# A change to a kernel

A Trainium2 kernel in raw Bass. Each change is traced through the code before it is run; then its result is given, and at the end why.

## The inputs

From the reference program:

~~~python
D_MODEL = 1024
BATCH = 1
SEQ = 512
DEPTH = 2
N_HEADS = 16
N_KV_HEADS = 2
HEAD_DIM = 64
GROUP = N_HEADS // N_KV_HEADS
ROT_DIM = HEAD_DIM // 4
ROPE_THETA = 500000.0
WINDOW = 128
BLOCK = 128
CONV_CH = D_MODEL // 2
CONV_WIDTH = 31
D_FF = -(-(8 * D_MODEL) // (3 * 256)) * 256
EPS = 1e-6
Q_W = N_HEADS * HEAD_DIM
KV_W = N_KV_HEADS * HEAD_DIM
IN_W = Q_W + 2 * KV_W + 2 * CONV_CH + 2 * D_MODEL
SPLITS = tuple(int(s) for s in np.cumsum([Q_W, KV_W, KV_W, CONV_CH, CONV_CH, D_MODEL])[:])
DEPTH_2 = 1
EXPAND = 2
D_MIX = EXPAND * D_MODEL
D_SSD = D_MIX // 2
D_SB = D_MIX - D_SSD
N_SSD_HEADS = D_SSD // HEAD_DIM
N_SB_HEADS = D_SB // HEAD_DIM
SSD_GROUPS = 2
SSD_STATE = 128
CONV_WIDTH_2 = 4
D_CONV = D_SSD + 2 * SSD_GROUPS * SSD_STATE
SSD_CHUNK = 128
SB_BLOCK = 128
D_FF_2 = -(-8 * D_MODEL // (3 * 256)) * 256
N_MOD = 6
IN_SPLITS = [int(s) for s in np.cumsum([D_SSD, D_CONV, N_SSD_HEADS, D_SB, D_SB])]
D_IN_PROJ = IN_SPLITS[-1] + D_SB
def setup_inputs(seed=0):
    out = dict(first_inputs(seed))
    for name, value in second_inputs(seed + 1).items():
        if name != "x":
            out[name + "_2"] = value
    return out
def setup_inputs(seed=0):
    import zlib
    import numpy as np
    out = dict(_drawn_inputs(seed))
    spreads = {}
    factors = {'norm_mix': 4.391,
     'q_norm': 8.0,
     'k_norm': 8.0,
     'sinks': 8.0,
     'conv_b': 2.93,
     'conv_ln_g': 5.027,
     'conv_ln_b': 5.571,
     'norm_ffn': 2.827,
     'b_ada_2': 5.878,
     'norm1_w_2': 8.0,
     'conv_b_2': 64.0,
     'd_skip_2': 200.0,
     'ssd_norm_w_2': 173.07,
     'q_norm_w_2': 80.627,
     'k_norm_w_2': 86.918,
     'norm2_w_2': 22.727}
    for name, (base, spread) in spreads.items():
        noise = np.random.default_rng([zlib.crc32(name.encode()), seed]).standard_normal(out[name].shape)
        drawn = base * np.exp(spread * noise) if base else spread * noise
        out[name] = __import__('jax').numpy.asarray(drawn.astype(out[name].dtype))
    for name, factor in factors.items():
        out[name] = (out[name] * factor).astype(out[name].dtype)
    return out
~~~

## The kernel

This version passes the check below. Parts that the changes do not touch are left out, as marked.

~~~python
import concourse.bass as bass
from concourse import mybir
from contextlib import ExitStack
F32, F32R, BF16, I32 = mybir.dt.float32, mybir.dt.float32r, mybir.dt.bfloat16, mybir.dt.int32
ACT, ALU = mybir.ActivationFunctionType, mybir.AluOpType
AX = mybir.AxisListType
P, T, D = 128, 512, 1024
HALF = T // 2
KT = D // P
BLK = T // P
DEPTH = 2
HD, NH = 64, 16
# ... lines 13 to 23 left out
    at, out = 0, {}
# ... lines 25 to 37 left out
def build(nc, x_t, stream, ffn, ada, params, consts, masks, out_t):
    ctx = ExitStack()
    with ctx:
        def sb(name, shape, dt=F32, on=ctx):
            return on.enter_context(nc.sbuf_tensor(name, shape, dt))
        def stage(name):
            return ctx.enter_context(nc.semaphore(name))
# ... lines 45 to 52 left out
        hh, hl = sb("hh", [P, KT, T], F32R), sb("hl", [P, KT, T], F32R)
# ... lines 54 to 88 left out
            cl = sb("cl", [P, CT, T], F32R, region)
        with ExitStack() as region:
            ah, al = sb("ah", [P, FT * T], F32R, region), sb("al", [P, FT * T], F32R, region)
        with ExitStack() as region:
            act_full = sb("act_full", [P, FT, T], F32, region)
            set_h, set_l = sb("set_h", [P, 4, 3 * HALF], F32R, region), sb("set_l", [P, 4, 3 * HALF], F32R, region)
# ... lines 95 to 101 stand in the diff
                ah_01, al_01 = sb("ah_01", [P, 2, T], F32R, splits), sb("al_01", [P, 2, T], F32R, splits)
        with ExitStack() as region:
            xc = sb("xc", [P, XT, T], F32, region)
            xg = sb("xg", [P, BLK, D], F32, region)
            z = sb("z", [P, KT, T], F32, region)
            cb = sb("cb", [P, 2, T], F32, region)
            carried = sb("carried", [P, 3, D], F32, region)
            with ExitStack() as before_heads:
                bn = sb("bn", [P, 2, BLK, P], F32, before_heads)
                xd = sb("xd", [P, D], F32, before_heads)
# ... lines 112 to 114 left out
            sb("under_v2", [P, BLK, D], F32, region)
# ... lines 116 to 121 left out
        with ExitStack() as region:
# ... lines 123 to 126 left out
            v2 = sb("v2", [P, BLK, D], F32, region)
# ... lines 128 to 131 left out
        bank = ctx.enter_context(nc.psum_tensor("bank", [P, 8, T], F32))
# ... lines 133 to 135 left out
        SB_AT, SB_ALL, SB_FIRST = {0: 0, 1: 512, 2: 896, 3: 1152}, 1280, 896
        SB_BANK = [{j: (3 * e + min(j, 2)) * T + (2 * P if j == 3 else 0) for j in range(BLK)} for e in range(2)]
        part_at = [slice(SB_FIRST, SB_ALL), slice(0, SB_FIRST)]
# ... lines 139 to 153 left out
        hh_ready, hl_ready = stage("hh_ready"), stage("hl_ready")
        x_new = stage("x_new")
# ... lines 156 to 166 left out
        ffn_silu, ffn_act, ah_ready, al_ready = (stage(n) for n in ("ffn_silu", "ffn_act", "ah_ready", "al_ready"))
# ... lines 168 to 194 left out
        v2_copied = stage("v2_copied")
        hi_half, lo_half = stage("hi_half"), stage("lo_half")
        second_weighed = stage("second_weighed")
        lo_first = stage("lo_first")
        last_half, x_last_half, z_ready = stage("last_half"), stage("x_last_half"), stage("z_ready")
# ... lines 200 to 206 stand in the diff
            at = l * LAYER_COLS + LAYER_PARAMS[name][0] + j
            return par[:, at:at + n]
        def par_m(name, j=0, n=1, rows=P):
            at = DEPTH * LAYER_COLS + MIX_PARAMS[name][0] + j
            return par[0:rows, at:at + n]
# ... lines 212 to 233 left out
        N_PRODUCTS, N_SUMS, N_SETS = 7 * FT, 4, 12
        POOL_RESTS = 10
        ITEM_HALF = [2, 4, 5, 6, 7, 0, 1]
        S1, S3, S2, S4 = 0, 1, 2, 3
# ... lines 238 to 245 left out
        def at_sixth(p):
            return 7 * p + 3
        def at_second(p):
            return 7 * p + 4
        def at_seventh(p):
            return 7 * p + 5
# ... lines 252 to 254 left out
        def gate_raw(p):
            return raw[:, 0, :] if p % 2 else pair_raw[:, 0, :]
        def up_raw(p):
            return raw[:, 1, :] if p % 2 else pair_raw[:, 1, :]
# ... lines 259 to 265 left out
            return 4 * FT * l + 4 * p + 3
        def gate_scaled(l, p):
            return gate_second(l, p) + 1
        PAIR_LOADS = 16 * FT // 2
        LEFT, RIGHT = slice(0, HALF), slice(HALF, T)
# ... lines 271 to 276 stand in the diff
            return tmp[:, p % 2, :]
        def up_tmp(p):
            return tmp[:, 4 + p % 2, :]
        def act_split(kk):
            s = kk % 4
# ... lines 282 to 346 left out
        def _(sp):
# ... lines 348 to 385 left out
            for l in range(DEPTH):
# ... lines 387 to 402 left out
                for p in range(FT):
# ... lines 404 to 407 left out
                    else:
                        sp.wait_ge(item_lo, n0 + at_second(p - 2))
                        sp.wait_ge(mixed, s0 + N_SUMS * (p - 1))
                    sp.dma_start(gate_raw(p), ffn[l * 2 * FT + 2 * p]).then_inc(tile_in[2 * (p % 2)], 16)
# ... lines 412 to 415 left out
                    sp.dma_start(up_raw(p), ffn[l * 2 * FT + 2 * p + 1]).then_inc(tile_in[2 * (p % 2) + 1], 16)
                sp.wait_ge(mixed, s0 + N_SUMS * FT)
# ... lines 418 to 423 left out
            for t in range(KT):
                sp.wait_ge(x_new, XN + 8 + t + 1)
# ... lines 426 to 428 left out
        def _(pool):
            def rest(c, slot, raw_slot):
                pool.wait_ge(hi_ready, c + 1)
                nc.gpsimd.tensor_tensor(wl[:, slot, :], raw[:, raw_slot, :], wh[:, slot, :].bitcast(F32),
                                        ALU.subtract).then_inc(lo_ready, 1)
# ... lines 434 to 461 left out
            def step_values(l):
                pool.wait_ge(lin_free, M_LAYER * l + M_VT + 2)
                nc.gpsimd.tensor_tensor(v_step[:, 1:BLK, :], v[:, 1:BLK, :], v[:, 0:BLK - 1, :], ALU.subtract).then_inc(v_stepped, 1)
            done = 2
            pool.wait_ge(lo_ready, 2)
            for l in range(DEPTH):
# ... lines 468 to 485 left out
                def mix_up(p):
                    pool.wait_ge(tile_in[2 * (p % 2) + 1], l * PAIR_LOADS + pair_landed(p))
                    if p:
                        pool.wait_ge(mixed, s0 + N_SUMS * p)
                        pool.wait_ge(item_lo, n0 + at_fifth(p - 1))
                    nc.gpsimd.tensor_tensor(mix[:, S1, :], up_raw(p)[:, 0:T], up_raw(p)[:, T:D], ALU.add).then_inc(mixed, 1)
                def mix_firsts(p):
# ... lines 493 to 509 stand in the diff
                mix_up(0)
                mix_firsts(0)
                mix_three(0)
                mix_four(0)
                item_rest(at_first(0), gate_raw(0)[:, 0:T])
                item_rest(at_fifth(0), mix[:, S1, :])
                mix_up(1)
                item_rest(at_sixth(0), mix[:, S2, :])
                item_rest(at_second(0), gate_raw(0)[:, T:D])
                item_rest(at_seventh(0), mix[:, S3, :])
                mix_firsts(1)
                item_rest(at_first(1), gate_raw(1)[:, 0:T])
                item_rest(at_fifth(1), mix[:, S1, :])
                mix_three(1)
                item_rest(at_fourth(0), up_raw(0)[:, T:D])
                item_rest(at_third(0), mix[:, S4, :])
                item_rest(at_sixth(1), mix[:, S2, :])
# ... lines 527 to 534 left out
            def ssd_rest(t):
                pool.wait_ge(ssdh_ready, t + 1)
                nc.gpsimd.tensor_tensor(sl_[:, t, :], z[:, t, :], sh_[:, t, :].bitcast(F32), ALU.subtract).then_inc(ssdl_ready, 1)
# ... lines 538 to 543 left out
            def square_rest(i):
                item = SB + S_HEADS + i
                pool.wait_ge(sq_ready, item + 1)
                nc.gpsimd.tensor_tensor(square_lo[:, i % 2, :], tmp[:, item % 2, :], square_hi[:, i % 2, :].bitcast(F32), ALU.subtract).then_inc(square_split, 1)
# ... lines 548 to 565 left out
            def soft_rest(t, p, e):
                pool.wait_ge(soft_ready, piece(t, p, e) + 1)
                nc.gpsimd.tensor_tensor(soft_lo[:, e, part_at[p]], soft[e][:, part_at[p]], soft_hi[:, e, part_at[p]].bitcast(F32), ALU.subtract).then_inc(soft_split, 1)
# ... lines 569 to 597 left out
        def _(act):
            links = [0]
            def link(instruction):
                links[0] += 1
                instruction.then_inc(act_linked, 1)
                act.wait_ge(act_linked, links[0])
# ... lines 604 to 609 left out
            def round_slot(c, slot, raw_slot, landed, wait_used=True):
# ... lines 611 to 613 left out
                af(wh[:, slot, :], raw[:, raw_slot, :], ACT.Copy).then_inc(hi_ready, 1)
# ... lines 615 to 618 left out
            def root_of(item, dst, src, mean):
                act.wait_ge(sq_used, item)
                af(dst, src, ACT.Sqrt, bias=eps[0:src.shape[0], :], scale=mean).then_inc(root_ready, 1)
            def root_of_sum(n):
                act.wait_ge(sum_ready, n)
                af(root[:, :] if n <= N1 else bank[:, 5, :], bank[:, 4, :], ACT.Sqrt, bias=eps[:, :], scale=1.0 / D).then_inc(root_ready, 1)
            act.dma_start(par[:, 0:KT], params[:, 0:KT]).then_inc(norm_in, 16)
            def first_gained(t):
                act.wait_ge(tile_in[t // 2], 16)
                af(hh[:, t, :], x[:, t, :], ACT.Copy, scale=par_l(0, "norm_mix", t)).then_inc(hh_ready, 1)
# ... lines 629 to 632 left out
            def round_half(c, half):
                act.wait_ge(raw_in[c], 16)
                at = slice(half * T, half * T + T)
                af(wh[:, c, at], raw[:, c, at], ACT.Copy).then_inc(hi_ready if half else hi_half, 1)
# ... lines 637 to 653 left out
            for l in range(DEPTH):
                c0, m0, s0 = l * C_LAYER, l * M_LAYER, l * SQ_LAYER
                if l:
                    for t in range(KT):
                        act.wait_ge(x_new, 16 * l - 8 + t + 1)
                        af(hh[:, t, :], x[:, t, :], ACT.Copy, scale=par_l(l, "norm_mix", t)).then_inc(hh_ready, 1)
# ... lines 660 to 665 left out
                def products(i):
                    n = PRODUCTS_AT.get(i, 0)
                    for j in range(multiplied[0], multiplied[0] + n):
                        act.wait_ge(glu_ready, CT * l + 2)
                        w = par_l(l, "conv_w", TAPS + j)
                        if j == 0:
                            af(conv[:, 1, :], glu[:, 1, 0:T], ACT.Identity, bias=par_l(l, "conv_b", 1), scale=w).then_inc(tap_ready, 1)
                        else:
                            if j > 4:
                                act.wait_ge(tap_added, N_ADDS * l + j - 4)
                            af(th[:, 0, 4 + (j - 1) % 4, :], glu[:, 1, j:j + T], ACT.Copy, scale=w).then_inc(tap_ready, 1)
                    multiplied[0] += n
                for t in range(CT):
                    round_chunk(c0 + C_U + 2 * t + RW)
                    act.wait_ge(lin_free, m0 + M_U + 2 * t + 1)
                    af(tmp[:, 2 + t % 2, :], tmp[:, 2 + t % 2, :], ACT.Tanh, scale=0.5).then_inc(half_tanh, 1)
# ... lines 682 to 698 left out
                for t in range(KT):
# ... lines 700 to 703 left out
                    af(q[:, t, :], bank[:, M_Q[t] % 4, :], ACT.Copy, scale=par_l(l, "qk_gain", 1 + t)).then_inc(lin_free, 1)
# ... lines 705 to 709 left out
                af(tmp[:, QUAD_SUMS, :], bank[:, 4, :], ACT.Copy).then_inc(quads_out, 1)
# ... lines 711 to 716 left out
                def gate(g):
# ... lines 718 to 723 left out
                    af(th[:, 1 - g // 8, g % 8, :], tmp[:, 2 + g % 2, :], ACT.Tanh, scale=0.5).then_inc(gate_tanh, 1)
# ... lines 725 to 740 left out
                def merged_hi(m):
                    act.wait_ge(merged, KT * l + m + 1)
                    af(mh[:, m, :], tmp[:, 4 + m % 2, :], ACT.Copy, scale=0.5).then_inc(mh_ready, 1)
# ... lines 744 to 749 left out
                def probs_out(g):
# ... lines 751 to 753 left out
                    af(prob_t[:, g % 2, 0, :, :], bank[:, turned_bank, :].rearrange("p (a b) -> p a b", a=4), ACT.Copy).then_inc(turned_out, 1)
                def attention_out(g):
                    n, j = group(g)
                    act.wait_ge(pv_ready, 16 * l + g + 1)
                    af(q[:, 2 * j:2 * j + 2, n * P:n * P + P],
                       bank[:, 7, 0:2 * P].rearrange("p (a b) -> p a b", a=2), ACT.Copy).then_inc(pv_out, 1)
                for g in range(CO_FROM):
                    probs_out(g)
                    if g in (LN_NORM + 1, LN_NORM + 2):
                        for t in (0, 1) if g == LN_NORM + 1 else (2, 3):
                            act.wait_ge(conv_normed, CT * l + t + 1)
                            af(conv[:, t, :], conv[:, t, :], ACT.Identity, bias=par_l(l, "ln_b", t), scale=par_l(l, "ln_g", t)).then_inc(conv_scaled, 1)
                    if g in (LN_TANH, LN_TANH + 1):
                        for t in (0, 1) if g == LN_TANH else (2, 3):
                            act.wait_ge(conv_scaled, CT * l + t + 1)
                            af(tmp[:, LN_TMP[t], :], conv[:, t, :], ACT.Tanh, scale=0.5).then_inc(conv_tanh, 1)
# ... lines 770 to 779 left out
                    if g == LN_HI:
                        for t in range(CT):
                            act.wait_ge(silu_ready, CT * l + t + 1)
                            af(ch[:, t, :], conv[:, t, :], ACT.Copy, scale=0.5).then_inc(ch_ready, 1)
# ... lines 784 to 809 left out
                def item_round(n, src):
                    if n > 7:
                        act.wait_ge(product_done, n0 + n - 7)
                    af(item_of(wh, n), src, ACT.Copy).then_inc(item_hi, 1)
                def round_first(p):
                    act.wait_ge(tile_in[2 * (p % 2)], l * PAIR_LOADS + pair_landed(p))
                    item_round(at_first(p), gate_raw(p)[:, 0:T])
                def round_second(p):
                    item_round(at_second(p), gate_raw(p)[:, T:D])
                def round_fourth(p):
                    act.wait_ge(tile_in[2 * (p % 2) + 1], l * PAIR_LOADS + pair_landed(p))
                    item_round(at_fourth(p), up_raw(p)[:, T:D])
                def round_mixed(p, which, n):
                    act.wait_ge(mixed, s1 + N_SUMS * p + which + 1)
                    item_round(n, mix[:, which, :])
# ... lines 825 to 854 stand in the diff
                    if t == 5:
                        round_mixed(0, S2, at_sixth(0))
                        round_second(0)
                    if t == 6:
                        round_mixed(0, S3, at_seventh(0))
                        round_first(1)
                    if t == KT - 1:
                        round_mixed(1, S1, at_fifth(1))
                def silu(p):
                    act.wait_ge(pair_step, gate_scaled(l, p))
                    af(gate_tmp(p), gate_tmp(p), ACT.Silu).then_inc(ffn_silu, 1)
                def act_hi(kk):
# ... lines 867 to 870 left out
                    af(h[:, s, :], act_full[:, kk, :], ACT.Copy).then_inc(ah_ready, 1)
                act.wait_ge(set_lo, N_SETS * l + N_SETS - 2)
                snap(0, 0, sums_tmp(0)[:, LEFT])
                round_fourth(0)
                round_mixed(0, S4, at_third(0))
                snap(0, 1, sums_tmp(0)[:, RIGHT])
# ... lines 877 to 879 left out
                round_mixed(1, S2, at_sixth(1))
                round_second(1)
                snap(0, 2, up_tmp(0)[:, LEFT])
                round_mixed(1, S3, at_seventh(1))
                for p in range(1, FT):
                    more = p + 1 < FT
                    snap(p, 0, sums_tmp(p)[:, LEFT])
                    if more:
                        round_first(p + 1)
                        round_mixed(p + 1, S1, at_fifth(p + 1))
                        round_fourth(p)
                        round_mixed(p, S4, at_third(p))
# ... lines 892 to 932 left out
            def norm1_gain(t):
                af(norm1_gained[:, t, :], x[:, t, :], ACT.Copy, scale=mod_gain[:, 0, t:t + 1]).then_inc(gained, 1)
            def norm1_root_of(h):
                act.wait_ge(sum_ready, N1 + 1 + h)
                af(norm1_root[h], norm1_sum[h], ACT.Sqrt, bias=eps[:, :], scale=1.0 / D).then_inc(root_ready, 1)
            link(af(touched[:, :], eps[:, :], ACT.Sqrt))
            act.wait_ge(mod_ready, 2)
            for t in range(6):
                act.wait_ge(x_new, XN - 8 + t + 1)
                norm1_square(t, slice(0, T)).then_inc(sq_ready, 1)
# ... lines 943 to 948 left out
            for u in range(2 * KT):
                h, t = u // KT, u % KT
                act.wait_ge(xn_ready, u + 1)
                af(hh[:, t, half_cols[h]], norm1_shift[u % 4], ACT.Copy).then_inc(hh_ready, 1)
                if u == 0:
                    act.wait_ge(x_new, XN)
# ... lines 955 to 995 left out
            def y_root(g):
                act.wait_ge(y_summed, g + 1)
                af(bank[:, 4 + g, :], bank[:, 4 + g, :], ACT.Sqrt, bias=eps[:, :], scale=1.0 / (D // 2)).then_inc(root_ready, 1)
            for t in range(KT):
# ... lines 1000 to 1006 left out
                if t == 0:
                    for g in range(2):
                        act.wait_ge(bn_turned, g + 1)
                        af(bn[:, g, :, :].rearrange("p a b -> p (a b)"), bank[:, 4 + g, :], ACT.Copy).then_inc(bn_out, 1)
            def copy_v(t):
# ... lines 1012 to 1014 left out
                af(v_tmp[t % 2][:, :], bank[:, V_BANK[t % 2], :], ACT.Copy).then_inc(v2_copied, 1)
# ... lines 1016 to 1041 left out
            for t in range(KT):
# ... lines 1043 to 1047 left out
                af(sh_[:, t, :], z[:, t, :], ACT.Copy).then_inc(ssdh_ready, 1)
            def head_root_of(j):
                act.wait_ge(sq_used, SB + S_HEADS + j + 1)
                af(bank[:, HEAD_BANK[j], :], bank[:, HEAD_BANK[j], :], ACT.Sqrt, bias=eps[:, :], scale=1.0 / HD).then_inc(head_root, 1)
# ... lines 1052 to 1071 left out
            def weights(t, p):
                for e in range(2):
                    act.wait_ge(cum_ready, piece(t, p, e) + 1)
                    if p and e:
                        second, bank_of = slice(SB_AT[1], SB_FIRST), SB_BANK[e][1]
# ... lines 1077 to 1141 left out
        def _(dve):
            links = [0]
            tt, ts, stt = nc.vector.tensor_tensor, nc.vector.tensor_scalar, nc.vector.scalar_tensor_tensor
            roots = [0]
            def link(instruction):
                links[0] += 1
                instruction.then_inc(dve_linked, 1)
                dve.wait_ge(dve_linked, links[0])
# ... lines 1150 to 1173 left out
            for l in range(DEPTH):
                c0, m0 = l * C_LAYER, l * M_LAYER
                def gained_rest(nu, t, gain):
                    dve.wait_ge(hh_ready, 8 * nu + t + 1)
                    stt(hl[:, t, :], x[:, t, :], gain, hh[:, t, :].bitcast(F32), ALU.mult, ALU.subtract).then_inc(hl_ready, 1)
# ... lines 1179 to 1223 left out
                def taps(n):
                    for t, j in own[tapped[0]:tapped[0] + n]:
# ... lines 1226 to 1230 left out
                        if j == TAPS - 1:
                            ts(conv[:, t, :], acc, par_l(l, "conv_b", t), None, ALU.add).then_inc(conv_ready, 1)
                    tapped[0] += n
                for t in range(CT):
# ... lines 1235 to 1246 left out
                    stt(glu[:, t, TAPS - 1:], tmp[:, 2 + t % 2, :], 1.0, tmp[:, 5, :], ALU.add, ALU.mult).then_inc(glu_ready, 1)
# ... lines 1248 to 1253 left out
                for t in range(KT):
                    if t == 1:
                        invert(bank[:, 4, :], bank[:, 4, :])
                    if t == 2:
                        taps(K_TAPS)
                        dve.wait_ge(lin_free, m0 + M_KNORM)
                        stt(k[:, :], k[:, :], par_l(l, "qk_gain", 0), bank[:, 4, :], ALU.mult, ALU.mult).then_inc(lin_free, 1)
# ... lines 1261 to 1278 left out
                def maxima(g):
# ... lines 1280 to 1294 left out
                    tt(pairs_of(sink_arg[:, s, :]), of_heads(par_l(l, "sink", 0, NH)), pairs_of(neg_max[:, s, :]), ALU.add).then_inc(max_ready, 1)
# ... lines 1296 to 1309 left out
                def gate_attention(m):
                    dve.wait_ge(gate_tanh, 16 * l + m + 1)
                    stt(q[:, m, :], th[:, 1, m, :], 1.0, q[:, m, :], ALU.add, ALU.mult).then_inc(gated, 1)
                def scaled_silu(t):
                    dve.wait_ge(conv_tanh, CT * l + t + 1)
                    stt(conv[:, t, :], tmp[:, LN_TMP[t], :], 1.0, conv[:, t, :], ALU.add, ALU.mult).then_inc(silu_ready, 1)
                def out_rest(t):
                    dve.wait_ge(ch_ready, CT * l + t + 1)
                    stt(cl[:, t, :], conv[:, t, :], 0.5, ch[:, t, :].bitcast(F32), ALU.mult, ALU.subtract).then_inc(cl_ready, 1)
                def gate_conv(m, b):
# ... lines 1320 to 1324 left out
                    stt(th[:, 0, m, :], th[:, 0, m, :], 1.0, bank[:, b, :], ALU.add, ALU.mult).then_inc(co_out, 1)
# ... lines 1326 to 1332 left out
                def merged_rest(m):
                    dve.wait_ge(mh_ready, KT * l + m + 1)
                    stt(ml[:, m, :], tmp[:, 4 + m % 2, :], 0.5, mh[:, m, :].bitcast(F32), ALU.mult, ALU.subtract).then_inc(ml_ready, 1)
# ... lines 1336 to 1416 left out
                dve.wait_ge(pv_out, 16 * l + 16)
                gate_attention(KT - 2)
                merge(KT - 2)
                gate_attention(KT - 1)
                merge(KT - 1)
# ... lines 1422 to 1455 stand in the diff
                        b_rest(t - 1)
                    if 1 <= t <= 4:
                        difference(t - 1)
# ... lines 1459 to 1472 stand in the diff
                def gate_first_half(p):
                    dve.wait_ge(product_done, n0 + at_second(p))
                    dve.wait_ge(snapped, 3 * (FT * l + p) + 1)
                    if p >= 2:
                        dve.wait_ge(ffn_act, FT * l + p - 1)
                    else:
                        dve.wait_ge(sq_used, l * SQ_LAYER + SQ_FFN + KT)
                    tt(gate_tmp(p)[:, LEFT], sums_tmp(p)[:, LEFT], bank[:, PAIR_BANKS[p % 2][1], LEFT], ALU.add).then_inc(pair_step, 1)
                def up_second_half(p):
                    dve.wait_ge(product_done, n0 + at_seventh(p))
                    dve.wait_ge(snapped, 3 * (FT * l + p) + 3)
                    dve.wait_ge(set_lo, set0 + N_SETS)
                    tt(up_tmp(p)[:, RIGHT], up_tmp(p)[:, LEFT], bank[:, PAIR_BANKS[p % 2][2], LEFT], ALU.add).then_inc(pair_step, 1)
                def gate_second_half(p):
                    dve.wait_ge(product_done, n0 + at_third(p))
                    tt(gate_tmp(p)[:, RIGHT], sums_tmp(p)[:, RIGHT], bank[:, PAIR_BANKS[p % 2][2], LEFT], ALU.add).then_inc(pair_step, 1)
                    dve.wait_ge(pair_step, gate_second(l, p))
# ... lines 1490 to 1498 stand in the diff
                def act_rest(kk):
                    dve.wait_ge(ah_ready, FT * l + kk + 1)
                    h, low, s = act_split(kk)
                    tt(low[:, s, :], act_full[:, kk, :], h[:, s, :].bitcast(F32), ALU.subtract).then_inc(al_ready, 1)
                invert(rstd[:, :], root[:, :])
                gate_first_half(0)
                dve.wait_ge(item_lo, n0 + POOL_RESTS)
                item_rest(at_second(1), gate_raw(1)[:, T:D])
                up_second_half(0)
                item_rest(at_seventh(1), mix[:, S3, :])
                for p in range(1, FT):
                    more = p + 1 < FT
                    if more:
                        item_rest(at_first(p + 1), gate_raw(p + 1)[:, 0:T])
                        item_rest(at_fifth(p + 1), mix[:, S1, :])
                    item_rest(at_fourth(p), up_raw(p)[:, T:D])
                    gate_second_half(p - 1)
                    item_rest(at_third(p), mix[:, S4, :])
                    if more:
                        item_rest(at_sixth(p + 1), mix[:, S2, :])
# ... lines 1519 to 1524 left out
                    if more:
                        item_rest(at_second(p + 1), gate_raw(p + 1)[:, T:D])
                    up_second_half(p)
                    if more:
                        item_rest(at_seventh(p + 1), mix[:, S3, :])
# ... lines 1530 to 1538 left out
                def modulate(a):
# ... lines 1540 to 1542 left out
                    if kk:
                        stt(acc, w, c_k, acc, ALU.mult, ALU.add).then_inc(ada_used, 1)
# ... lines 1545 to 1568 left out
                def down_added(t):
# ... lines 1570 to 1573 left out
                    tt(x[:, t, :], x[:, t, :], bank[:, t, :], ALU.add).then_inc(x_new, 1)
# ... lines 1575 to 1582 left out
                if l + 1 == DEPTH:
# ... lines 1584 to 1593 left out
                    half_added(6, 1).then_inc(x_new, 1)
# ... lines 1595 to 1603 left out
            def norm1_shifted(u):
# ... lines 1605 to 1608 left out
                if u >= 4:
                    dve.wait_ge(hl_ready, 8 * N1 + u - 3)
                stt(norm1_shift[u % 4], norm1_root[h], mod[:, t:t + 1], norm1_gained[:, t, half_cols[h]], ALU.mult, ALU.add).then_inc(xn_ready, 1)
            def norm1_rest(u):
                h, t = u // KT, u % KT
                dve.wait_ge(hh_ready, 8 * N1 + u + 1)
                tt(hl[:, t, half_cols[h]], norm1_shift[u % 4], hh[:, t, half_cols[h]].bitcast(F32), ALU.subtract).then_inc(hl_ready, 1)
# ... lines 1616 to 1618 left out
            half_added(7, 1).then_inc(x_new, 1)
# ... lines 1620 to 1630 left out
            for i in range(XT):
# ... lines 1632 to 1643 left out
                if i == 2:
# ... lines 1645 to 1654 left out
                    tt(running_split[HD:P, :], acs_t[HD:P, :], running_split[HD:P, :].bitcast(F32), ALU.subtract).then_inc(dt_ready, 1)
# ... lines 1656 to 1658 left out
                if i == 8:
                    dve.wait_ge(end_ready, 1)
                    nc.vector.tensor_copy(rstd_col, bank[:, 7, RSTD_AT:RSTD_AT + BLK])
                    tt(to_end[:, :, :].rearrange("p a b -> p (a b)"), bank[:, 7, END_AT:END_AT + BLK * NH], acs_n.rearrange("p a b -> p (a b)"), ALU.subtract).then_inc(run_diff, 1)
# ... lines 1663 to 1696 left out
            def run_differences(t):
# ... lines 1698 to 1700 left out
                for e in range(2):
                    h, dst = 2 * t + e, within[t % 2][e]
                    link(tt(blocks_of(dst), blocks_of(bank[:, e, :]), acs_n[:, :, h].unsqueeze(2).to_broadcast([P, BLK, P]), ALU.subtract))
                    ts(dst, dst, 0.0, None, ALU.min).then_inc(run_diff, 1)
# ... lines 1705 to 1750 left out
            def norm_head(i):
                dst, gain = (q2[:, i, :], q_gain[:, :]) if i < 8 else (k2[:, i - 8, :], par_m("k_gain"))
# ... lines 1753 to 1882 left out
        def _(pe):
# ... lines 1884 to 1934 left out
            for l in range(DEPTH):
# ... lines 1936 to 1960 left out
                if l:
                    shared_tiles(c0 + C_U, range(3), inputs_and_sum, lambda s: pe.wait_ge(x_new, 16 * l - 8 + s + 1))
                else:
# ... lines 1964 to 1974 left out
                    def hi_lo(s, kk):
                        pe.wait_ge(hl_ready, kk + 1)
# ... lines 1977 to 2139 left out
                for m in range(2, KT):
                    if m >= 4:
                        pe.wait_ge(x_new, 16 * l + m - 3)
                    c = c0 + C_WO + m
                    tile(c, c % RW, m % 4, mh, ml)
                n0, set0 = l * N_PRODUCTS, l * N_SETS
                def product(n, dst, xh, xl, start, before=lambda kk: None):
                    pe.wait_ge(item_lo, n0 + n)
                    high, low = item_of(wh, n), item_of(wl, n)
                    for kk in range(4):
                        before(kk)
                        w = slice(kk * P, kk * P + P)
                        mm(dst, high[:, w], xh[:, kk, :], start=start and kk == 0, stop=False, skip_group_check=not start)
                        mm(dst, high[:, w], xl[:, kk, :], start=False, stop=False, skip_group_check=not start)
                        last = mm(dst, low[:, w], xh[:, kk, :], start=False, stop=kk == 3, skip_group_check=not start)
                    last.then_inc(product_done, 1)
                def bank_of(p, i):
                    return bank[:, PAIR_BANKS[p % 2][i], LEFT]
                def first_product(p):
                    if p >= 2:
                        pe.wait_ge(ffn_act, FT * l + p - 1)
                    product(at_first(p), bank_of(p, 0), hh[:, 0:4, LEFT], hl[:, 0:4, LEFT], True,
                            (lambda kk: pe.wait_ge(hl_ready, 16 * l + 8 + kk + 1)) if p == 0 else lambda kk: None)
                def fifth_product(p):
                    if p >= 2:
                        pe.wait_ge(pair_step, gate_second(l, p - 2))
                    product(at_fifth(p), bank_of(p, 2), hh[:, 0:4, RIGHT], hl[:, 0:4, RIGHT], True,
# ... lines 2167 to 2173 stand in the diff
                        pe.wait_ge(pair_step, gate_first(l, p - 2))
                    if p == 0:
                        pe.wait_ge(hl_ready, 16 * l + 16)
                    product(at_second(p), bank_of(p, 1), hh[:, 4:8, LEFT], hl[:, 4:8, LEFT], True)
                def seventh_product(p):
# ... lines 2179 to 2185 stand in the diff
                def third_product(p):
                    pe.wait_ge(pair_step, up_second(l, p))
                    product(at_third(p), bank_of(p, 2), hh[:, 4:8, RIGHT], hl[:, 4:8, RIGHT], False)
                for p in range(FT):
                    first_product(p)
# ... lines 2191 to 2213 left out
                def pair_added(m):
                    if m in (5, 6, 7):
                        pe.wait_ge(ffn_act, FT * l + FT - 1)
# ... lines 2217 to 2220 left out
                    elif m == 0:
                        pe.wait_ge(ffn_act, FT * l + FT)
# ... lines 2223 to 2237 left out
            def last_two(m, first, width):
                ends = []
                for kk in (FT - 2, FT - 1):
                    high, low, s = act_split(kk)
                    at = slice(first, first + width)
                    slot, w, dst = (cd + kk) % RW, slice(m * P, m * P + P), bank[:, m, first:first + width]
# ... lines 2244 to 2263 left out
            pe.wait_ge(x_new, XN - 8 + 5)
# ... lines 2265 to 2271 left out
            def first_blocks(c, banks, rounded, rests):
# ... lines 2273 to 2278 left out
                pe.wait_ge(hl_ready, rests)
# ... lines 2280 to 2282 left out
            for u in range(1, 2 * KT):
                h, kk = u // KT, u % KT
                pe.wait_ge(hl_ready, 8 * N1 + u + 1)
# ... lines 2286 to 2291 left out
            pe.wait_ge(x_new, XN)
# ... lines 2293 to 2610 left out
def arrange(inputs):
# ... lines 2612 to 2614 left out
    pairs = np.stack([heads[:NH // 2], heads[NH // 2:]], axis=1).reshape(-1)
# ... lines 2616 to 2627 left out
        at = np.cumsum([0, NH * HD, P, P, CT * P, CT * P, D, D])
# ... lines 2629 to 2640 left out
    at = np.cumsum([0, D, XT * P, NH, D, D, D])
# ... lines 2642 to 2670 left out
    for at in range(0, P, 16):
# ... lines 2672 to 2697 left out
~~~

## The check

Each version is built for the chip and then run in the instruction-level simulator with its race detector on. The run must end, and the outputs must be finite and agree with the reference within bounds. A version can fail by a data race, a semaphore race, a deadlock, NaN or inf, wrong values, a read of memory that it has not written, or a refusal by the build. The simulator fills memory that was never written with NaN and refuses most reads of bytes that still belong to an earlier tile.

## Change 1, to the kernel above

~~~diff
--- before.py
+++ after.py
@@ -95,7 +95,7 @@
             with ExitStack() as pairs:
                 pair_raw = sb("pair_raw", [P, 2, D], F32, pairs)
                 mix = sb("mix", [P, 4, T], F32, pairs)
-                g12 = sb("g12", [P, 4, HALF], F32, pairs)
+                g_left = sb("g_left", [P, 4, T], F32, pairs)
             with ExitStack() as splits:
                 ah_23, al_23 = sb("ah_23", [P, 2, T], F32R, splits), sb("al_23", [P, 2, T], F32R, splits)
                 sb("under_mix", [P, 4, T], F32, splits)
@@ -200,7 +200,7 @@
         ssd_added = stage("ssd_added")
         mixed = stage("mixed")
         item_hi, item_lo, product_done = stage("item_hi"), stage("item_lo"), stage("product_done")
-        g12_ready, set_ready, set_hi, set_lo = (stage(n) for n in ("g12_ready", "set_ready", "set_hi", "set_lo"))
+        g_ready, set_ready, set_hi, set_lo = (stage(n) for n in ("g_ready", "set_ready", "set_hi", "set_lo"))
         snapped, pair_step = stage("snapped"), stage("pair_step")
         act_scaled = stage("act_scaled")
         def par_l(l, name, j=0, n=1):
@@ -271,6 +271,10 @@
         PAIR_BANKS = [(5, 6, 7), (0, 1, 2)]
         def set_tmp(t):
             return tmp_flat[:, (2 + 2 * (t % 2)) * T:(2 + 2 * (t % 2)) * T + 3 * HALF]
+        def g_of(t):
+            return g_left[:, t, :] if t < 4 else act_full[:, 12 + t, :]
+        def t1_of(t):
+            return act_full[:, 20 + t // 2, (t % 2) * HALF:(t % 2) * HALF + HALF]
         def sums_tmp(p):
             return tmp[:, 2 + p % 2, :]
         def gate_tmp(p):
@@ -493,17 +497,17 @@
                     pool.wait_ge(tile_in[2 * (p % 2)], l * PAIR_LOADS + pair_landed(p))
                     if p:
                         pool.wait_ge(item_lo, n0 + at_seventh(p - 1))
-                    nc.gpsimd.tensor_tensor(mix[:, S3, :], gate_raw(p)[:, 0:T], up_raw(p)[:, 0:T], ALU.add).then_inc(mixed, 1)
+                    nc.gpsimd.tensor_tensor(mix[:, S3, :], gate_raw(p)[:, 0:T], up_raw(p)[:, 0:T], ALU.subtract).then_inc(mixed, 1)
                 def mix_three(p):
                     pool.wait_ge(mixed, s0 + N_SUMS * p + 1)
                     if p:
                         pool.wait_ge(item_lo, n0 + at_sixth(p - 1))
-                    nc.gpsimd.tensor_tensor(mix[:, S2, :], mix[:, S1, :], gate_raw(p)[:, 0:T], ALU.add).then_inc(mixed, 1)
+                    nc.gpsimd.tensor_tensor(mix[:, S2, :], mix[:, S1, :], gate_raw(p)[:, 0:T], ALU.subtract).then_inc(mixed, 1)
                 def mix_four(p):
                     pool.wait_ge(mixed, s0 + N_SUMS * p + 3)
                     if p:
                         pool.wait_ge(item_lo, n0 + at_third(p - 1))
-                    nc.gpsimd.tensor_tensor(mix[:, S4, :], mix[:, S2, :], gate_raw(p)[:, T:D], ALU.add).then_inc(mixed, 1)
+                    nc.gpsimd.tensor_tensor(mix[:, S4, :], gate_raw(p)[:, T:D], mix[:, S2, :], ALU.subtract).then_inc(mixed, 1)
                 def item_rest(n, src):
                     pool.wait_ge(item_hi, n0 + n)
                     nc.gpsimd.tensor_tensor(item_of(wl, n), src, item_of(wh, n).bitcast(F32), ALU.subtract).then_inc(item_lo, 1)
@@ -825,30 +829,32 @@
                 def snap(p, i, dst):
                     act.wait_ge(product_done, n0 + [at_first(p), at_sixth(p), at_seventh(p)][i])
                     af(dst, bank[:, PAIR_BANKS[p % 2][0], LEFT], ACT.Copy).then_inc(snapped, 1)
-                def differences_hi(t):
-                    act.wait_ge(set_ready, KT * l + t + 1)
-                    af(hh[:, t, RIGHT], set_tmp(t)[:, 0:HALF], ACT.Copy).then_inc(set_hi, 1)
-                def sets_hi(t):
-                    act.wait_ge(set_ready, KT * l + t + 1)
-                    af(set_h[:, t - 4, HALF:3 * HALF], set_tmp(t)[:, HALF:3 * HALF], ACT.Copy, scale=-1.0).then_inc(set_hi, 1)
+                def difference_hi(t):
+                    act.wait_ge(set_ready, N_SETS * l + t + 1)
+                    af(hh[:, t, RIGHT], t1_of(t), ACT.Copy).then_inc(set_hi, 1)
+                def second_set_hi(t):
+                    act.wait_ge(set_ready, N_SETS * l + 2 * t - 3)
                     af(set_h[:, t - 4, 0:HALF], set_tmp(t)[:, 0:HALF], ACT.Copy).then_inc(set_hi, 1)
+                def last_sets_hi(t):
+                    act.wait_ge(set_ready, N_SETS * l + 2 * t - 2)
+                    af(set_h[:, t - 4, HALF:3 * HALF], set_tmp(t)[:, HALF:3 * HALF], ACT.Copy).then_inc(set_hi, 1)
                 for t in range(KT):
                     act.wait_ge(used, c0 + C_WO + t + 1)
                     if t < 4:
                         round_chunk(c0 + C_WO + t + RW)
                     act.wait_ge(x_new, 16 * l + t + 1)
                     gain = par_l(l, "norm_ffn", t)
-                    if t < 4:
-                        af(g12[:, t, :], x[:, t, RIGHT], ACT.Copy, scale=gain).then_inc(g12_ready, 1)
+                    af(g_of(t), x[:, t, :], ACT.Copy, scale=gain).then_inc(g_ready, 1)
                     square(s0 + SQ_FFN + t, x[:, t, :])
                     if t < 4:
                         af(hh[:, t, LEFT], x[:, t, LEFT], ACT.Copy, scale=gain).then_inc(hh_ready, 1)
                     else:
                         af(hh[:, t, :], x[:, t, :], ACT.Copy, scale=gain).then_inc(hh_ready, 1)
                     if 1 <= t <= 4:
-                        differences_hi(t - 1)
+                        difference_hi(t - 1)
                     if t >= 4:
-                        sets_hi(t)
+                        second_set_hi(t)
+                        last_sets_hi(t)
                     if t == 4:
                         round_first(0)
                         round_mixed(0, S1, at_fifth(0))
@@ -1422,34 +1428,30 @@
                 merged_rest(KT - 2)
                 merged_rest(KT - 1)
                 n0, set0 = l * N_PRODUCTS, l * N_SETS
-                def half_rest(t):
+                def b_rest(t):
                     dve.wait_ge(hh_ready, 8 * (2 * l + 1) + t + 1)
-                    stt(hl[:, t, LEFT], x[:, t, LEFT], par_l(l, "norm_ffn", t), hh[:, t, LEFT].bitcast(F32), ALU.mult, ALU.subtract).then_inc(hl_ready, 1)
+                    at = LEFT if t < 4 else slice(0, T)
+                    tt(hl[:, t, at], g_of(t)[:, at], hh[:, t, at].bitcast(F32), ALU.subtract).then_inc(hl_ready, 1)
                 def difference(t):
-                    dve.wait_ge(g12_ready, 4 * l + t + 1)
-                    if t >= 2:
-                        dve.wait_ge(set_lo, set0 + t - 1)
-                    stt(set_tmp(t)[:, 0:HALF], x[:, t, LEFT], par_l(l, "norm_ffn", t), g12[:, t, :], ALU.mult, ALU.subtract).then_inc(set_ready, 1)
+                    dve.wait_ge(g_ready, KT * l + t + 1)
+                    tt(t1_of(t), g_of(t)[:, RIGHT], g_of(t)[:, LEFT], ALU.subtract).then_inc(set_ready, 1)
                 def difference_rest(t):
                     dve.wait_ge(set_hi, set0 + t + 1)
-                    tt(hl[:, t, RIGHT], set_tmp(t)[:, 0:HALF], hh[:, t, RIGHT].bitcast(F32), ALU.subtract).then_inc(set_lo, 1)
+                    tt(hl[:, t, RIGHT], t1_of(t), hh[:, t, RIGHT].bitcast(F32), ALU.subtract).then_inc(set_lo, 1)
                 def three_sets(t):
-                    gain, dst = par_l(l, "norm_ffn", t), set_tmp(t)
-                    dve.wait_ge(x_new, 16 * l + t + 1)
-                    dve.wait_ge(set_lo, set0 + (t - 1 if t < 6 else 2 * t - 6))
-                    link(stt(dst[:, 0:HALF], x[:, t, RIGHT], gain, g12[:, t - 4, :], ALU.mult, ALU.subtract))
-                    link(stt(dst[:, HALF:T], x[:, t - 4, LEFT], par_l(l, "norm_ffn", t - 4), dst[:, 0:HALF], ALU.mult, ALU.add))
-                    stt(dst[:, T:3 * HALF], x[:, t, LEFT], gain, dst[:, HALF:T], ALU.mult, ALU.subtract).then_inc(set_ready, 1)
-                def sets_rest(t):
-                    dve.wait_ge(set_hi, set0 + 4 + 2 * (t - 4) + 1)
-                    stt(set_l[:, t - 4, HALF:3 * HALF], set_tmp(t)[:, HALF:3 * HALF], -1.0, set_h[:, t - 4, HALF:3 * HALF].bitcast(F32), ALU.mult, ALU.subtract).then_inc(set_lo, 1)
-                    dve.wait_ge(set_hi, set0 + 4 + 2 * (t - 4) + 2)
+                    g, dst = g_of(t), set_tmp(t)
+                    dve.wait_ge(g_ready, KT * l + t + 1)
+                    dve.wait_ge(set_lo, set0 + (4 if t < 6 else 2 * t - 6))
+                    tt(dst[:, 0:HALF], g[:, RIGHT], t1_of(t - 4), ALU.subtract).then_inc(set_ready, 1)
+                    tt(dst[:, HALF:T], g[:, RIGHT], g_of(t - 4)[:, RIGHT], ALU.subtract)
+                    dve.wait_ge(set_ready, set0 + 2 * t - 3)
+                    tt(dst[:, T:3 * HALF], g[:, LEFT], dst[:, 0:HALF], ALU.subtract).then_inc(set_ready, 1)
+                def second_set_rest(t):
+                    dve.wait_ge(set_hi, set0 + 2 * t - 3)
                     tt(set_l[:, t - 4, 0:HALF], set_tmp(t)[:, 0:HALF], set_h[:, t - 4, 0:HALF].bitcast(F32), ALU.subtract).then_inc(set_lo, 1)
-                def b_rest(t):
-                    if t < 4:
-                        half_rest(t)
-                    else:
-                        gained_rest(2 * l + 1, t, par_l(l, "norm_ffn", t))
+                def last_sets_rest(t):
+                    dve.wait_ge(set_hi, set0 + 2 * t - 2)
+                    tt(set_l[:, t - 4, HALF:3 * HALF], set_tmp(t)[:, HALF:3 * HALF], set_h[:, t - 4, HALF:3 * HALF].bitcast(F32), ALU.subtract).then_inc(set_lo, 1)
                 for t in range(KT):
                     if t >= 1:
                         add_square(l * SQ_LAYER + SQ_FFN, t - 1)
@@ -1459,14 +1461,16 @@
                     if 2 <= t <= 5:
                         difference_rest(t - 2)
                     if t >= 5:
-                        sets_rest(t - 1)
+                        second_set_rest(t - 1)
+                        last_sets_rest(t - 1)
                     dve.wait_ge(used, c0 + C_WO + t + 1)
                     tt(x[:, t, :], x[:, t, :], bank[:, t % 4, :], ALU.add).then_inc(x_new, 1)
                     if t >= 4:
                         three_sets(t)
+                second_set_rest(KT - 1)
                 add_square(l * SQ_LAYER + SQ_FFN, KT - 1)
                 b_rest(KT - 1)
-                sets_rest(KT - 1)
+                last_sets_rest(KT - 1)
                 def item_rest(n, src):
                     dve.wait_ge(item_hi, n0 + n)
                     tt(item_of(wl, n), src, item_of(wh, n).bitcast(F32), ALU.subtract).then_inc(item_lo, 1)
@@ -1490,9 +1494,9 @@
                     tt(gate_tmp(p), gate_tmp(p), rstd[:, :], ALU.mult).then_inc(pair_step, 1)
                 def activate(p):
                     dve.wait_ge(ffn_silu, FT * l + p + 1)
-                    stt(act_full[:, p, LEFT], bank[:, PAIR_BANKS[p % 2][0], LEFT], -1.0, gate_tmp(p)[:, LEFT], ALU.mult, ALU.mult)
+                    tt(act_full[:, p, LEFT], bank[:, PAIR_BANKS[p % 2][0], LEFT], gate_tmp(p)[:, LEFT], ALU.mult)
                     dve.wait_ge(pair_step, up_second(l, p))
-                    stt(act_full[:, p, RIGHT], up_tmp(p)[:, RIGHT], -1.0, gate_tmp(p)[:, RIGHT], ALU.mult, ALU.mult).then_inc(ffn_act, 1)
+                    tt(act_full[:, p, RIGHT], up_tmp(p)[:, RIGHT], gate_tmp(p)[:, RIGHT], ALU.mult).then_inc(ffn_act, 1)
                 def scale_act(kk):
                     dve.wait_ge(ffn_act, FT * l + kk + 1)
                     tt(act_full[:, kk, :], act_full[:, kk, :], rstd[:, :], ALU.mult).then_inc(act_scaled, 1)
@@ -2167,7 +2171,7 @@
                             (lambda kk: pe.wait_ge(set_lo, set0 + kk + 1)) if p == 0 else lambda kk: None)
                 def sixth_product(p):
                     pe.wait_ge(snapped, 3 * (FT * l + p) + 1)
-                    product(at_sixth(p), bank_of(p, 0), set_h[:, :, HALF:T], set_l[:, :, HALF:T], False,
+                    product(at_sixth(p), bank_of(p, 0), set_h[:, :, 0:HALF], set_l[:, :, 0:HALF], False,
                             (lambda kk: pe.wait_ge(set_lo, set0 + 4 + 2 * kk + 1)) if p == 0 else lambda kk: None)
                 def second_product(p):
                     if p >= 2:
@@ -2179,7 +2183,7 @@
                     pe.wait_ge(snapped, 3 * (FT * l + p) + 2)
                     if p == 0:
                         pe.wait_ge(set_lo, set0 + N_SETS)
-                    product(at_seventh(p), bank_of(p, 0), set_h[:, :, 0:HALF], set_l[:, :, 0:HALF], False)
+                    product(at_seventh(p), bank_of(p, 0), set_h[:, :, HALF:T], set_l[:, :, HALF:T], False)
                 def fourth_product(p):
                     pe.wait_ge(snapped, 3 * (FT * l + p) + 3)
                     product(at_fourth(p), bank_of(p, 0), set_h[:, :, T:3 * HALF], set_l[:, :, T:3 * HALF], False)
~~~

### Trace

1. Hunks in order.
- H1: `g12` [P,4,HALF] becomes `g_left` [P,4,T].
- H2: semaphore `g12_ready` is renamed `g_ready`.
- H3: `g_of(t)` is `g_left` for t<4 and `act_full` rows 16..19 for t=4..7; `t1_of(t)` is `act_full` rows 20, 21, by halves.
- H4: Pool `mix` S3, S2, S4 change sign.
- H5: ACT helpers; `set_ready` counts in `N_SETS`; `g_of(t)` is written for all t.
- H6: DVE `b_rest`, `difference`, `three_sets`, the rests.
- H7: DVE loop order and tail.
- H8: `activate` loses the -1.
- H9, H10: sixth and seventh products swap `set_h`/`set_l` columns.

2. Algebra. A11, A12 are the gate halves, A21, A22 the up halves. B11 = g(t<4) LEFT, B12 = g(t<4) RIGHT, B21 = g(t≥4) LEFT, B22 = g(t≥4) RIGHT.
- Pool: S1 = A21+A22, S3 = A11−A21, S2 = S1−A11, S4 = A12−S2.
- DVE: T1 = B12−B11; `dst[0:HALF]` = B22−T1 = T2; `dst[HALF:T]` = B22−B12 = T3; `dst[T:]` = B21−T2.
- Products: P1 = A11·B11, P2 = A12·B21, P5 = S1·T1, P6 = S2·T2 (columns 0:HALF), P7 = S3·T3 (HALF:T), P4' = A22·(B21−T2), P3 = S4·B22.
- Bank 0 snaps: P1, U2 = P1+P6, U3 = U2+P7; it ends at U3+P4'.
- Gate left = P1+P2. Up right = U3+P5. Gate right = U2+P5+P3. Up left = U3 − A22(T2−B21).
These are the Winograd identities with true signs, so dropping -1 in `activate` is right.

3. Counts. `set_ready` per layer: `difference` 0..3 give 1..4; `three_sets(t)` gives 2t−3 and 2t−2, so 5,6 at t=4 and 11,12 at t=7. The total is 12 = `N_SETS`. `set_hi` gives 1..4 from `difference_hi` (index 3 in trip 4, before the sets), then 5,6 up to 11,12. `set_lo` follows the same order: `difference_rest(3)` in trip 5 precedes `second_set_rest(4)`. `g_ready` is 8 per layer, matching `KT * l + t + 1`. PE's sixth product waits `set_lo` 5,7,9,11, which are the `second_set_rest` of kk=0..3 and cover columns 0:HALF. The seventh waits 12. All counts agree.

4. DVE order in trip t: `add_square(t−1)`, `b_rest(t−1)`, `difference(t−1)` for t in 1..4, `difference_rest(t−2)` for t in 2..5, the set rests for t≥5, `x[t] +=` with `x_new`, then `three_sets(t)` for t≥4.

5. Can `three_sets(4)` meet its new wait? The line is `dve.wait_ge(set_lo, set0 + (4 if t < 6 else 2 * t - 6))`; before the change t=4 waited for `t - 1` = 3. Layer 0, `set0` = 0, running the DVE increments of `set_lo`:
- Trip 2: `difference_rest(0)` gives 1.
- Trip 3: `difference_rest(1)` gives 2.
- Trip 4: `difference_rest(2)` gives 3. The `t >= 5` branch is skipped. `x[4]` is added. `three_sets(4)` waits `g_ready` ≥ 5, then `set_lo` ≥ 4.
- The fourth increment is `difference_rest(3)`, issued in trip 5 under `if 2 <= t <= 5: difference_rest(t - 2)`.

That instruction stands after the wait in the same DVE stream. The Trainium skill, page "PSUM — Partial Sum Buffer", states that the VectorE queue is strict FIFO, so it cannot run ahead of the wait.

6. Does another engine raise `set_lo`? The printed increments are `difference_rest`, `second_set_rest` and `last_sets_rest`, all on DVE: 4+4+4 = 12 per layer. That equals `N_SETS`, which the unchanged waits `set0 + N_SETS` and `set0 = l * N_SETS` rely on. The passing version also had 4 + 2×4 = 12 from DVE, so a further incrementer would break `set0`. `set_lo` stays at 3 and DVE stops in trip 4 of layer 0 on every schedule.

7. The other engines at that point. ACT trip 4 writes `g_of(4)`, `hh[4]`, runs `difference_hi(3)` (`set_ready` 4 is met), then `second_set_hi(4)` waits `set_ready` ≥ 5, which only `three_sets(4)` gives. ACT stops. PE waits `x_new, 16 * l + m - 3`, at most 4 for m=7, and finishes its tiles; `product` then waits `item_lo`, behind `item_hi` from ACT's `round_first(0)`, which follows the stuck wait. Nothing moves.

8. Is a fault met before the hang? The new accesses of trips 0..4 matter.
- `g_of(t)` write: ACT waits `x_new, 16 * l + t + 1` before reading `x[:, t, :]`.
- `difference(t)` reads `g_of(t)` behind `g_ready` t+1, its exact producer.
- `b_rest(t)` reads `g_of(t)` behind `hh_ready`, which rides on a later ACT instruction of the same trip; `g_ready` t+1 is waited only afterwards, in `difference(t)`. The printed wait therefore names a later instruction on the writer's queue and not the writer, a possible flag at most.
- `difference_hi(t)` reads `t1_of(t)` behind `set_ready` t+1; `difference_rest(t)` reads it behind `set_hi` t+1, which follows that chain.
- The four `t1_of` slices are distinct halves of rows 20 and 21, so no reuse wait is needed in `difference`.

9. Aliasing. `g_left` grows by 4×256×4 = 4096 bytes per partition, and `act_full` rows 16..21 are written earlier than before. Rows up to 21 exist: D_FF = 2816, FT = 22. These regions overlap the mixer's region, whose layout stands in lines left out, so which tensor lies under them cannot be determined here. The writes follow `used, c0 + C_WO + t + 1` and `x_new`, after the merge. The `pairs` scope takes 8+8+8 = 24 KiB. The `splits` scope prints 4+4, 8 and 4+4 KiB, also 24 KiB, so the region does not grow.

10. Past the hang, briefly. `three_sets(5)` waits 4 with `set_lo` at 6; t=6 waits 6 for slot 0's rests, t=7 waits 8 for slot 1's. The third `tt` reads `dst[0:HALF]` behind `set_ready` 2t−3. The operands of `three_sets` and of Pool's `mix` sums are fp32 SBUF from partition 0, legal on DVE and Pool. `activate(16..21)` overwrites the borrowed rows long after `set_lo` reaches 12.

11. Weighing. Signs and totals are consistent. The wait for `set_lo` ≥ 4 in `three_sets(4)` needs an increment that DVE issues only after it, which holds on every schedule in layer 0. A race flag on `b_rest` or on aliased bytes is possible earlier but is not shown by the printed lines. The forecast is a deadlock.

Verdict before the run: it deadlocks (chance of passing: 2 in 100).

### Result

The version deadlocked.

~~~text
DeadlockException: Deadlock detected!
simulate(): machine quiescent with 14 timeline(s) still parked — deadlock:
  Core 0: DVE waits for an instruction of its own.
  The program has branches, so an instruction said to be still to come may never run.
  Core 0: DVE is stuck at I-6872 (TensorTensor, kernel.py:1445): set_lo (Sem252) is 3 and must be >= 4. DVE I-6882 (TensorTensor, kernel.py:1440) would add 1, but comes 6 instructions after this wait, on the same engine; 20 more instructions would add to it.
  Core 0: ACT is stuck at I-2717 (Activation, kernel.
~~~

## Trying a fix

Step 5 found this fault. DVE's stuck I-6872 is the first subtraction of `three_sets(4)`: `set_lo` stands at 3 and must be 4. I-6882, six instructions later, is `difference_rest(3)` of trip 5. The message is cut at ACT. Restoring `t - 1` asks for 3.

~~~diff
--- before.py
+++ after.py
@@ -1442,5 +1442,5 @@
                     g, dst = g_of(t), set_tmp(t)
                     dve.wait_ge(g_ready, KT * l + t + 1)
-                    dve.wait_ge(set_lo, set0 + (4 if t < 6 else 2 * t - 6))
+                    dve.wait_ge(set_lo, set0 + (t - 1 if t < 6 else 2 * t - 6))
                     tt(dst[:, 0:HALF], g[:, RIGHT], t1_of(t - 4), ALU.subtract).then_inc(set_ready, 1)
                     tt(dst[:, HALF:T], g[:, RIGHT], g_of(t - 4)[:, RIGHT], ALU.subtract)
~~~

At t = 4 the wait is 3, met by `difference_rest(2)`, and still covers `t1_of(0)`. At t = 5 it stays 4, below the 6 already reached; t = 6 and 7 keep 6 and 8 for slot reuse. No count moves. The remaining risk is what the hang hid: `g_of(5)` to `g_of(7)` over bytes whose earlier use stands in left-out lines, and the second layer's reuse of `act_full`. Chance of passing: 77 in 100.

The patched version passed the check.

The pass confirms that the hang came from the wait in `three_sets(4)`, and the check found no fault behind it. It does not prove the value 3 is needed, and the patched version was not run on a chip. The fault is cured and the rest of the change kept. At t = 4 the wait still orders more than slot reuse asks, since no `set_tmp` slot is being reused then. Issuing `difference_rest(3)` between the addition to `x[:, 4, :]` and `three_sets(4)` is another cure, untested; before that addition it would hang, since ACT issues `difference_hi(3)` only after its wait for that `x_new`.

## Why change 1 failed

A wait cannot be met by an increment that the same engine issues later. The rule comes from the order of the code. The version before the change asked for `t - 1`, a count that the difference rests of earlier trips and of the same trip had already issued.

A chip would hang too (not run): the Trainium skill, "PSUM — Partial Sum Buffer", states that the VectorE queue is strict FIFO.

The trace in hindsight. Step 5 decided it, and step 6 excluded another incrementer by the total 12. Step 9 left the aliasing to left-out lines; step 7's account of PE goes beyond the printed message. The trace named no second fault, and the pass showed none. Its two doubts, `b_rest` reading `g_of(t)` behind `hh_ready` and the early writes to `act_full` rows 16 to 21, stand unchanged in the patched version, so the checker flags neither; that pass settles nothing about the chip. The pass also agrees with step 2's signs.

To carry over. When a wait value on a semaphore that the waiting engine itself increments is changed, count that engine's increments in program order up to the wait on each trip that reaches it, and add what other engines can give by then. When a buffer's earlier user moves elsewhere, check whether the reuse wait still guards anything on those trips.
